# A change to a kernel

A Trainium2 kernel in Tile. Each change is traced through the code before it is run; then its result is given, and at the end why.

## The reference

~~~python
import numpy as np
def setup_inputs():
    batch, seq, dim = 32, 512, 1024
    return {
        "x": np.random.randn(batch, seq, dim).astype(np.float32),
    }
def reference(x: np.ndarray) -> np.ndarray:
    return np.sum(x, axis=-1).astype(np.float32)
import numpy as _np_drawn
_drawn = setup_inputs
def setup_inputs():
    _np_drawn.random.seed(184264718)
    return _drawn()
~~~

## The kernel

This version passes the check below.

~~~python
from contextlib import ExitStack
import concourse.bass as bass
import concourse.tile as tile
from concourse import mybir
from concourse._compat import with_exitstack
def issue_first_load_at_entry(nc):
    main, *rest = nc.main_func.blocks
    SP = mybir.EngineType.SP
    for block in rest:
        insts = list(block.instructions)
        at = next(
            (k for k, i in enumerate(insts) if isinstance(i, mybir.InstDMACopy) and i.engine == SP),
            None,
        )
        if at is None:
            continue
        load = insts.pop(at)
        assert not load.sync_info.on_wait
        block.instructions = insts
        entry = list(main.instructions)
        k = next(k for k, i in enumerate(entry) if isinstance(i, mybir.InstDrain) and i.engine == SP)
        main.instructions = entry[:k] + [load] + entry[k:]
        return
@with_exitstack
def kernel_body(
    ctx: ExitStack,
    tc: tile.TileContext,
    x: bass.AP,
    out: bass.AP,
):
    nc = tc.nc
    nc.at_finalize(issue_first_load_at_entry)
    tc.close()
    tc.compile()
    fp32 = mybir.dt.float32
    P = 128
    batch, seq, dim = x.shape
    rows = batch * seq
    J = rows // P
    BIG = 16
    x_r = x.flatten_outer_dims()
    out_r = out.rearrange("b s -> (b s)")
    ONE = BIG
    TWO = J - ONE
    def region(first, n):
        lo, hi = first * P, (first + n) * P
        return (
            x_r[lo:hi, :].rearrange("(p j) d -> p j d", j=n),
            out_r[lo:hi].rearrange("(p j) -> p j", j=n),
        )
    x_a, out_a = region(0, ONE)
    x_b, out_b = region(ONE, TWO)
    def rows_from(j, n):
        if j < ONE:
            return x_a[:, j : j + n, :]
        return x_b[:, j - ONE : j - ONE + n, :]
    last = J // BIG - 1
    tail = last * BIG
    FIRST = 7
    c, width = 536, 488
    bufs = [
        ctx.enter_context(nc.sbuf_tensor(f"rows_{k}", [P, BIG * dim + 4], fp32))
        for k in range(3)
    ]
    sums = ctx.enter_context(nc.sbuf_tensor("sums", [P, J], fp32))
    unread = [
        ctx.enter_context(nc.psum_tensor(f"unread_{k}", [P, dim], fp32)) for k in range(4)
    ]
    def semaphore(name):
        return ctx.enter_context(nc.semaphore(name=name))
    def block_of(t, a, n):
        return t[:, a * dim : (a + n) * dim].rearrange("p (n d) -> p n d", d=dim)
    def load(dst, src, k):
        sem = semaphore(f"load_{k}")
        nc.sync.dma_start(out=dst, in_=src).then_inc(sem, 16)
        return sem
    summed = semaphore("summed")
    def vec(j, block):
        n = block.shape[1]
        return nc.vector.tensor_reduce(
            out=sums[:, j : j + n],
            in_=block,
            axis=mybir.AxisListType.X,
            op=mybir.AluOpType.add,
        )
    def halves(dst, src):
        n = src.shape[-1] // 2
        return nc.vector.tensor_tensor_reduce(
            out=src[:, :n],
            in0=src[:, :n],
            in1=src[:, n:],
            scale=1.0,
            scalar=0.0,
            op0=mybir.AluOpType.add,
            op1=mybir.AluOpType.add,
            accum_out=dst,
        )
    acts = semaphore("acts")
    n_acts = 0
    def act(j, src, landed=None):
        nonlocal n_acts
        if landed is not None:
            nc.scalar.wait_ge(landed, 16)
        if n_acts >= len(unread):
            nc.scalar.wait_ge(acts, n_acts - len(unread) + 1)
        nc.scalar.activation(
            out=unread[n_acts % len(unread)][:, :],
            in_=src,
            func=mybir.ActivationFunctionType.Copy,
            accum_out=sums[:, j : j + 1],
        ).then_inc(acts, 1)
        n_acts += 1
    t = bufs[0]
    block = block_of(t, 0, FIRST)
    landed = load(block, rows_from(tail, FIRST), "first")
    loads = [(landed, tail, block)]
    for g in range(last):
        t = bufs[(1 + g) % 3]
        if g > 0:
            nc.sync.wait_ge(summed, max(1, g - 1))
        block = block_of(t, 0, BIG)
        loads.append((load(block, rows_from(g * BIG, BIG), g), g * BIG, block))
    a = BIG - 1
    t = bufs[(1 + last) % 3]
    whole = t[:, a * dim + c : BIG * dim + 2]
    part = t[:, a * dim : a * dim + c]
    nc.vector.memset(whole[:, width + 1 :], 0.0)
    for landed, j, block in loads[:-1]:
        nc.vector.wait_ge(landed, 16)
        vec(j, block).then_inc(summed, 1)
    nc.sync.wait_ge(summed, last - 1)
    six = load(block_of(t, FIRST, 6), rows_from(tail + FIRST, 6), "six")
    two = load(block_of(t, FIRST + 6, 2), rows_from(tail + FIRST + 6, 2), "two")
    j = tail + a
    row = rows_from(j, 1)[:, 0, :]
    left = load(part, row[:, :c], "left")
    right = load(whole[:, 1 : width + 1], row[:, c:], "right")
    paired = semaphore("paired")
    pieces = (loads[-1] + (7,), (six, tail + FIRST, block_of(t, FIRST, 6), 2),
              (two, tail + FIRST + 6, block_of(t, FIRST + 6, 2), 1))
    for k, (landed, first, block, n_act) in enumerate(pieces):
        n = block.shape[1]
        nc.vector.wait_ge(landed, 16)
        for q in range(n - n_act):
            op = halves(sums[:, first + q : first + q + 1], block[:, q, :])
            if q == n - n_act - 1:
                op.then_inc(paired, 1)
        for q in range(n - n_act, n):
            act(first + q, block[:, q, :], landed if q == n - n_act else None)
    early = semaphore("early")
    nc.scalar.wait_ge(acts, 7)
    nc.scalar.wait_ge(paired, 1)
    nc.scalar.wait_ge(two, 16)
    nc.scalar.dma_start(out=out_b[:, : TWO - BIG], in_=sums[:, ONE : J - BIG]).then_inc(early, 16)
    nc.scalar.dma_start(out=out_a, in_=sums[:, :ONE]).then_inc(early, 16)
    nc.scalar.wait_ge(early, 32)
    carried = semaphore("carried")
    nc.vector.wait_ge(left, 16)
    halves(whole[:, :1], part).then_inc(carried, 1)
    nc.vector.wait_ge(right, 16)
    nc.vector.wait_ge(carried, 1)
    halves(sums[:, j : j + 1], whole).then_inc(paired, 1)
    stored = semaphore("stored")
    nc.sync.wait_ge(paired, len(pieces) + 1)
    nc.sync.wait_ge(acts, n_acts)
    nc.sync.dma_start(out=out_b[:, TWO - BIG :], in_=sums[:, J - BIG :]).then_inc(stored, 16)
    nc.sync.wait_ge(stored, 16)
_INS = ['x']
_OUTS = [((32, 512), 'float32')]
def kernel(**inputs):
    import numpy as _np
    import concourse.bacc as _bacc
    import concourse.tile as _tile
    from concourse import mybir as _mybir
    from concourse.bass_utils import run_bass_kernel_spmd as _run
    nc = _bacc.Bacc("TRN2", target_bir_lowering=False, num_devices=1)
    arrays, args = {}, []
    for name in _INS:
        a = _np.ascontiguousarray(inputs[name])
        if a.dtype.kind in "iu":
            a = a.astype(_np.int64)
        arrays[f"in_{name}_dram"] = a
        args.append(nc.dram_tensor(f"in_{name}_dram", a.shape, _mybir.dt.from_np(a.dtype), kind="ExternalInput").ap())
    for i, (shape, dtype) in enumerate(_OUTS):
        dt = _mybir.dt.from_np(_np.dtype(dtype))
        args.append(nc.dram_tensor(f"out_{i}_dram", shape, dt, kind="ExternalOutput").ap())
    with _tile.TileContext(nc) as tc:
        kernel_body(tc, *args)
    r = _run(nc, [arrays], core_ids=[0])
    got = tuple(r.results[0][f"out_{i}_dram"] for i in range(len(_OUTS)))
    return got[0]
~~~

## The check

Each version is built for the chip and then run in the instruction-level simulator with its race detector on. The run must end, and the outputs must be finite and agree with the reference within bounds. A version can fail by a data race, a semaphore race, a deadlock, NaN or inf, wrong values, a read of memory that it has not written, or a refusal by the build. The simulator fills memory that was never written with NaN and refuses most reads of bytes that still belong to an earlier tile. Tile gives a tile its slot at its first write; tiles of one tag take their slots in the order in which the code first writes them, while other ready work may be reordered; a deadlock over slots is found when the kernel is built.

## Change 1, to the kernel above

~~~diff
--- before.py
+++ after.py
@@ -56,8 +56,7 @@
         return x_b[:, j - ONE : j - ONE + n, :]
     last = J // BIG - 1
     tail = last * BIG
-    FIRST = 7
-    c, width = 536, 488
+    c, width = 464, 560
     bufs = [
         ctx.enter_context(nc.sbuf_tensor(f"rows_{k}", [P, BIG * dim + 4], fp32))
         for k in range(3)
@@ -110,58 +109,61 @@
             accum_out=sums[:, j : j + 1],
         ).then_inc(acts, 1)
         n_acts += 1
-    t = bufs[0]
-    block = block_of(t, 0, FIRST)
-    landed = load(block, rows_from(tail, FIRST), "first")
-    loads = [(landed, tail, block)]
+    loads = []
     for g in range(last):
-        t = bufs[(1 + g) % 3]
-        if g > 0:
-            nc.sync.wait_ge(summed, max(1, g - 1))
+        t = bufs[g % 3]
+        if g == 2:
+            nc.sync.wait_ge(loads[0][0], 16)
+        elif g > 2:
+            nc.sync.wait_ge(summed, g - 2)
         block = block_of(t, 0, BIG)
         loads.append((load(block, rows_from(g * BIG, BIG), g), g * BIG, block))
+    t = bufs[last % 3]
     a = BIG - 1
-    t = bufs[(1 + last) % 3]
+    j = tail + a
     whole = t[:, a * dim + c : BIG * dim + 2]
     part = t[:, a * dim : a * dim + c]
     nc.vector.memset(whole[:, width + 1 :], 0.0)
-    for landed, j, block in loads[:-1]:
+    nc.sync.wait_ge(summed, last - 2)
+    ten = load(block_of(t, 0, 10), rows_from(tail, 10), "ten")
+    four = load(block_of(t, 10, 4), rows_from(tail + 10, 4), "four")
+    line = rows_from(tail + 14, 2).rearrange("p n d -> p (n d)")
+    left = load(t[:, 14 * dim : a * dim + c], line[:, : dim + c], "left")
+    right = load(whole[:, 1 : width + 1], line[:, dim + c :], "right")
+    for landed, first, block in loads[:-1]:
         nc.vector.wait_ge(landed, 16)
-        vec(j, block).then_inc(summed, 1)
-    nc.sync.wait_ge(summed, last - 1)
-    six = load(block_of(t, FIRST, 6), rows_from(tail + FIRST, 6), "six")
-    two = load(block_of(t, FIRST + 6, 2), rows_from(tail + FIRST + 6, 2), "two")
-    j = tail + a
-    row = rows_from(j, 1)[:, 0, :]
-    left = load(part, row[:, :c], "left")
-    right = load(whole[:, 1 : width + 1], row[:, c:], "right")
+        vec(first, block).then_inc(summed, 1)
     paired = semaphore("paired")
-    pieces = (loads[-1] + (7,), (six, tail + FIRST, block_of(t, FIRST, 6), 2),
-              (two, tail + FIRST + 6, block_of(t, FIRST + 6, 2), 1))
-    for k, (landed, first, block, n_act) in enumerate(pieces):
+    landed, first, block = loads[-1]
+    nc.vector.wait_ge(landed, 16)
+    vec(first, block[:, :10, :]).then_inc(paired, 1)
+    for q in range(10, BIG):
+        act(first + q, block[:, q, :], landed if q == 10 else None)
+    pieces = ((ten, tail, block_of(t, 0, 10), 4), (four, tail + 10, block_of(t, 10, 4), 1))
+    for landed, first, block, n_act in pieces:
         n = block.shape[1]
         nc.vector.wait_ge(landed, 16)
         for q in range(n - n_act):
-            op = halves(sums[:, first + q : first + q + 1], block[:, q, :])
-            if q == n - n_act - 1:
-                op.then_inc(paired, 1)
+            halves(sums[:, first + q : first + q + 1], block[:, q, :])
         for q in range(n - n_act, n):
             act(first + q, block[:, q, :], landed if q == n - n_act else None)
+    act(j - 1, block_of(t, 14, 1)[:, 0, :], left)
     early = semaphore("early")
-    nc.scalar.wait_ge(acts, 7)
+    nc.scalar.wait_ge(acts, 6)
     nc.scalar.wait_ge(paired, 1)
-    nc.scalar.wait_ge(two, 16)
+    nc.scalar.wait_ge(left, 16)
     nc.scalar.dma_start(out=out_b[:, : TWO - BIG], in_=sums[:, ONE : J - BIG]).then_inc(early, 16)
     nc.scalar.dma_start(out=out_a, in_=sums[:, :ONE]).then_inc(early, 16)
     nc.scalar.wait_ge(early, 32)
     carried = semaphore("carried")
+    done = semaphore("done")
     nc.vector.wait_ge(left, 16)
     halves(whole[:, :1], part).then_inc(carried, 1)
     nc.vector.wait_ge(right, 16)
     nc.vector.wait_ge(carried, 1)
-    halves(sums[:, j : j + 1], whole).then_inc(paired, 1)
+    halves(sums[:, j : j + 1], whole).then_inc(done, 1)
     stored = semaphore("stored")
-    nc.sync.wait_ge(paired, len(pieces) + 1)
+    nc.sync.wait_ge(done, 1)
     nc.sync.wait_ge(acts, n_acts)
     nc.sync.dma_start(out=out_b[:, TWO - BIG :], in_=sums[:, J - BIG :]).then_inc(stored, 16)
     nc.sync.wait_ge(stored, 16)
~~~

### Trace

1. Hunks, in order.
 - Constants: `FIRST` goes; `c, width = 464, 560`, which moves the split inside the last row.
 - Loads: the early "first" load of seven tail rows goes; block g now lands in `bufs[g % 3]`, with waits on `loads[0][0]` or `summed`.
 - Tail: `t = bufs[last % 3]`, `j = tail + a`, one wait `summed >= last - 2`, then loads `ten`, `four`, `left`, `right`. `left` now also carries row 14.
 - Vector: the `vec` loop variable is `first`. `loads[-1]` gets one `vec` of 10 rows with `paired`, plus six `act` calls.
 - Pieces: `ten` (6 halves, 4 acts), `four` (3 halves, 1 act), then one `act` for row 14.
 - Stores: waits become `acts >= 6`, `paired >= 1`, `left >= 16`; a new semaphore `done` replaces the last `paired` count.

2. Constants. rows = 32*512 = 16384, so J = 128, TWO = 112, last = 7, tail = 112, a = 15, j = 127. Each buffer has 16388 floats. Buffer sizes are unchanged.

3. Does each buffer get overwritten only after its reader? Slots: g=0→0, 1→1, 2→2, 3→0, 4→1, 5→2, 6→0, tail→1.
 - g=0 and g=1 have no wait and fresh buffers. g=2 is also fresh; its wait on `load_0` only delays it.
 - g=3 waits `summed >= 1`: block 0 reduced, buffer 0 free.
 - g=4 waits 2, so block 1 is done. g=5 waits 3, so block 2 is done.
 - g=6 waits 4: block 3, the previous holder of buffer 0, is done.
 - The tail waits `summed >= 5`: block 4, the previous holder of buffer 1, is done.
 `summed` is incremented only by the six `vec` calls of `loads[:-1]`, in Vector order, so value k means blocks 0..k-1. No `act` reads a block before block 6, so Scalar has no older reads of buffer 1. The line `nc.sync.wait_ge(summed, last - 2)` closes it.

4. Can that ring stall? Sync needs `summed` 1..5. The Vector queue runs the memset, then waits for loads 0..5 in order. Load 5 needs `summed >= 3`, given by block 2, already loaded. Load 6 needs 4, and the tail needs 5, while the maximum is 6. Vector then waits for load 6, `ten`, `four`, `left`, `right`, all issued by Sync without a further wait. Scalar waits for load 6, `ten`, `four` and `left`, its own `acts`, `early` from its own two stores, and `paired`, which Vector raises right after load 6. There is no cycle.

5. The entry hook takes the first Sync DMA and asserts `not load.sync_info.on_wait`. The first Sync DMA is now load 0, issued at g=0 before any `wait_ge` on Sync, with a 16-row destination in the unused buffer 0. The assertion holds. Nothing else reads or writes buffer 0 before Vector's wait on `load_0`.

6. Does the tail layout in buffer 1 cover every float once?
 - `ten`: floats 0..10239. `four`: 10240..14335.
 - `left`: 14*1024 = 14336 up to 15360 + 464 = 15824, exclusive. Width 1488, equal to `line[:, : dim + c]`.
 - `whole` starts at 15824 and ends at 16386, so 562 floats. `right` fills `whole[:, 1:561]`, floats 15825..16384, width 560 = 2048 - 1488.
 - `whole[:, 0]` (15824) is the carry; `whole[:, 561]` (16385) is zeroed.
 Four disjoint loads, the carry and the zero fill the range. `line` merges n and d of `x_b[:, 110:112, :]`, whose n step is 1024 and d has 1024 unit steps, so the merge is a plain contiguous run.

7. Could the memset collide with blocks 1 or 4, which share the buffer? They write floats 0..16383, and the memset writes only 16385. `right` stops at 16384. The memset needs no order with any of them. It is read by the last `halves`, which waits for `carried`, raised by a later instruction of the Vector queue. The Trainium skill's PSUM page calls the Vector queue strict FIFO, and the increment fires on completion of the later instruction, so the memset is behind it.

8. Same-engine read after write: `halves(whole[:, :1], part)` writes float 15824 through the accumulator, and the next reads it. The Trainium skill's VectorE page warns that the DRAIN does not make this safe. Here `nc.vector.wait_ge(carried, 1)` stands between them, as the warning demands.

9. In-place halves. 562/2 = 281 and 464/2 = 232, both exact. Output equals in0 elementwise, and in1 is the disjoint other half. The part uses floats 15360..15823, while Scalar's `act(j - 1, block_of(t, 14, 1)...)` reads 14336..15359: disjoint although both hang on `left`. In `ten`, Vector rewrites rows 0..5 and Scalar reads rows 6..9; in `four`, Vector has 10..12 and Scalar 13. In block 6, Vector reads 0..9 and Scalar 10..15. No byte is shared.

10. Is every `sums` column written once? `vec` 0..5 gives 0..95. Block 6 has first = 96: `vec` writes 96..105, acts 106..111. `ten`: halves 112..117, acts 118..121. `four`: halves 122..124, act 125. The row-14 act writes j - 1 = 126; `j` is no longer a loop variable, so it is still 127. The last halves writes 127. All 128 columns, with the matching rows.

11. PSUM scratch: four tensors of 4 KiB, 16 KiB in all, touched by Scalar only. n_acts reaches 6+4+1+1 = 12. Act 4 waits `acts >= 1`, act 5 waits 2, act 11 waits 8: each reuse follows the completion of the act four earlier. `acts` has a single incrementing engine.

12. Early store: reads columns 16..111 and 0..15. Columns 106..111 are acts 0..5, covered by `acts >= 6`. Columns 96..105 come from the `vec` that raises `paired`. Columns 0..95 come from earlier Vector instructions, behind it in a FIFO queue. Later acts and halves write columns 112 and up, so the running store is undisturbed. `early` gets 16 twice and is waited for at 32, so no partial count is relied on.

13. Final store: columns 112..127. `done >= 1` comes from the last Vector instruction, so all halves are finished; `acts >= 12` covers the rest. `paired` has one increment and one wait value, so moving the last increment to `done` leaves no ambiguous count. Each load has its own semaphore, so waits at 16 mean all bytes landed.

14. Operand legality: `vec` of `block[:, :10, :]` gives a 10-column output; the acts keep [128,1024] to PSUM as before; every operand starts at partition 0, so no quadrant mismatch arises. Float 15825 as a DMA start is 4-byte aligned, as fp32 requires.

15. Weighing: no fault was met. The riskiest new access is the tail load into buffer 1 while block 5 may still be unreduced; `nc.sync.wait_ge(summed, last - 2)` closes it, since block 4 was that buffer's last holder. The next is the carry float 15824 between `left` and `right`, closed by the slice bounds. The forecast is a pass.

Verdict before the run: it passes the check (chance of passing: 92 in 100).

### Result

The version passed the check. It also gave the right result on a Trainium2 chip.

## Why change 1 passed

A near version failed with a data race:

~~~text
RaceCondition: Single-core race (core 0)
READ(sums) without proper synchronization with prior op WRITE(sums) which is DVE instruction #29, but this READ is only synchronized with DVE instructions through #26. The current op is SDMA packets on HWDGE queue of SP (qSPDynamicHW) engines 0,1,2,3,4,5,6,7,8,9,10,11,12,13,14,15 (#11 on engine 0).
[cut]
~~~

From that version to this one:

~~~diff
--- before.py
+++ after.py
@@ -145,7 +145,5 @@
         nc.vector.wait_ge(landed, 16)
         for q in range(n - n_act):
-            op = halves(sums[:, first + q : first + q + 1], block[:, q, :])
-            if q == n - n_act - 1:
-                op.then_inc(paired, 1)
+            halves(sums[:, first + q : first + q + 1], block[:, q, :])
         for q in range(n - n_act, n):
             act(first + q, block[:, q, :], landed if q == n - n_act else None)
@@ -159,11 +157,12 @@
     nc.scalar.wait_ge(early, 32)
     carried = semaphore("carried")
+    done = semaphore("done")
     nc.vector.wait_ge(left, 16)
     halves(whole[:, :1], part).then_inc(carried, 1)
     nc.vector.wait_ge(right, 16)
     nc.vector.wait_ge(carried, 1)
-    halves(sums[:, j : j + 1], whole).then_inc(paired, 1)
+    halves(sums[:, j : j + 1], whole).then_inc(done, 1)
     stored = semaphore("stored")
-    nc.sync.wait_ge(paired, len(pieces) + 1)
+    nc.sync.wait_ge(done, 1)
     nc.sync.wait_ge(acts, n_acts)
     nc.sync.dma_start(out=out_b[:, TWO - BIG :], in_=sums[:, J - BIG :]).then_inc(stored, 16)
~~~

The easiest place to break is the final store of `sums[:, J - BIG :]`, columns 112 to 127. Its last writer on Vector is `halves(sums[:, j : j + 1], whole)`, column 127. In this version only that instruction raises `done`, so `nc.sync.wait_ge(done, 1)` cannot pass before it completes. `nc.sync.wait_ge(acts, n_acts)` covers the Scalar columns at 12.

The near version kept one counter, `paired`. It was raised four times: by the 10-row `vec`, by the last pair of `ten`, by the last pair of `four`, and by the final `halves`. The store waited for `len(pieces) + 1`, which is 3 with two pieces. The last pair of `four` meets that count, so the store could start before the final row sum. The message fits: the SP queue's read of `sums` was ordered only through DVE instruction #26, while the write was #29. That #29 is the final `halves` and #26 the last pair of `four` is likely; the message gives no columns.

The deciding rule comes from the code and the message: a wait at 3 on a counter that reaches 4 does not cover the fourth increment's instruction. The near version on a chip: not run.

The trace in hindsight. The forecast was right. Step 13 decided it: `done` is raised by the last Vector instruction alone, and `paired` is left with one increment and one wait value. Step 3 closed the other real risk: the tail's wait is `summed >= 5`, which means block 4, the last holder of buffer 1, has been reduced. Recounted: 12 acts, 128 columns, `whole` of 562 floats, `left` of 1488 and `right` of 560. The result settles the buffer ring, the entry hook's assertion and the memset beside blocks 1 and 4 for this version, in the simulator and in the one stated chip result.

To carry over. When a change adds an increment to a shared completion counter or alters the list its wait is computed from, recount every increment and check that the wait value needs the last writer's, or that the last writer has its own semaphore.
